# Two-layer hybrid-attention transformer over 256 tokens with split float32 matmuls

A Trainium2 kernel in Tile, and a series of changes to it. Each change is traced through the code, then its result is given.

The kernel keeps 256 tokens of width 1024 in SBUF as `x` and runs two kinds of block, each for `L = 2` layers. Weights arrive as packed slabs through `fetch`, most are split by `split_sb` into a high and a low part, and `mm3` adds three products of the parts into PSUM. `gemm_tok` does this for each of two 128-token tiles in a "g" bank and hands the bank to a callback that scales it and, for some chunks, applies `rope` and transposes the result. `attn` computes masked scores in "s" banks, subtracts row maxima, takes `AF.Exp` on ScalarE, normalises on VectorE and multiplies by the values on TensorE. Tile supplies the semaphores, and each tag has a fixed number of slots: seven for "c", four for "g", three for "s" and one for "p".

## The inputs

The reference program's inputs, by name, type and shape:

~~~text
x: float32 [1, 256, 1024]
positions: int32 [1, 256]
ln1_gain: float32 [2, 1024]
w_in: float32 [2, 1024, 2866]
cmp_pos_k: float32 [2, 32, 64]
cmp_w1_k: float32 [2, 2048, 128]
cmp_w2_k: float32 [2, 128, 64]
cmp_pos_v: float32 [2, 32, 64]
cmp_w1_v: float32 [2, 2048, 128]
cmp_w2_v: float32 [2, 128, 64]
mla_q_norm: float32 [2, 256]
mla_w_uq: float32 [2, 256, 480]
mla_kv_norm: float32 [2, 128]
mla_w_ukv: float32 [2, 128, 640]
ret_gn_gain: float32 [2, 5, 64]
w_out: float32 [2, 1024, 1024]
ln2_gain: float32 [2, 1024]
w_up: float32 [2, 1024, 4096]
w_down: float32 [2, 4096, 1024]
final_gain: float32 [1024]
c_2: float32 [1, 1024]
positions_2: int32 [1, 256]
norm1_w_2: float32 [2, 1024]
norm2_w_2: float32 [2, 1024]
w_ada_2: float32 [2, 1024, 6144]
b_ada_2: float32 [2, 6144]
w_in_2: float32 [2, 1024, 5632]
pool_w_2: float32 [2, 4, 64, 64]
pool_scale_2: float32 [2, 256]
conv_w_2: float32 [2, 3, 256]
q_norm_w_2: float32 [2, 64]
k_norm_w_2: float32 [2, 64]
p_pool_2: float32 [2, 256, 1024]
p_conv_2: float32 [2, 256, 1024]
p_attn_2: float32 [2, 512, 1024]
w_out_2: float32 [2, 1024, 1024]
w_gate_2: float32 [2, 1024, 2816]
w_up_2: float32 [2, 1024, 2816]
w_down_2: float32 [2, 2816, 1024]
~~~

## The kernel

This version passes the check below. Parts that the changes do not touch are left out, as marked.

~~~python
import math
from contextlib import ExitStack
import numpy as np
import concourse.bass as bass
import concourse.tile as tile
from concourse import mybir
F32 = mybir.dt.float32
F32R = mybir.dt.float32r
BF16 = mybir.dt.bfloat16
I32 = mybir.dt.int32
AF = mybir.ActivationFunctionType
OP = mybir.AluOpType
AX = mybir.AxisListType
D = 1024
S = 256
L = 2
KD = D // 128
FF1 = 4096
FF2 = 2816
EPS = 1e-6
HD = 64
ROPE = {"p": (0, 8), "m": (8, 16), "r": (24, 32), "q": (56, 8)}
NF = 64
def _in_cols():
    off = np.cumsum([0, 384, 128, 128, 128, 128, 128, 128, 18, 256, 128, 32, 320, 320, 320, 320])
    (nsa_q, k_cmp, v_cmp, k_slc, v_slc, k_win, v_win, gate, cq, ckv, kpe, rq, rk, rv, rg) = [
        np.arange(a, b) for a, b in zip(off[:-1], off[1:])]
    q = nsa_q.reshape(2, 3, 64).transpose(1, 0, 2).ravel()
    g = gate.reshape(2, 3, 3).transpose(2, 1, 0).ravel()
    chunks = {
        "nq": q,
        "nk": np.concatenate([k_slc, k_win, k_cmp]),
        "nv": np.concatenate([v_slc, v_win, v_cmp]),
        "mla": np.concatenate([cq, ckv, kpe, g]),
        "rq": rq, "rk": rk, "rv": rv, "rg": rg,
    }
    return chunks
IN1 = _in_cols()
def _in2_cols():
    c = {}
    c["pool"] = np.arange(0, 256)
    u, b, cc = np.arange(256, 512), np.arange(512, 768), np.arange(768, 1024)
    c["cv0"] = np.concatenate([u[:128], cc[:128]])
    c["cv1"] = np.concatenate([u[128:], cc[128:]])
    c["cb"] = b
    for i, n in enumerate("qkv"):
        c["a" + n] = np.arange(1024 + 512 * i, 1024 + 512 * (i + 1))
    g = 2560 + np.arange(3072).reshape(3, 8, 128)
    for m in range(0, 8, 2):
        for b in range(3):
            c[f"g{m}{b}"] = np.concatenate([g[b, m], g[b, m + 1]])
    return c
IN2 = _in2_cols()
def _blk(W, cols=None):
    if cols is not None:
        W = W[:, cols]
    K, N = W.shape
    return W.reshape(K // 128, 128, N)
def _slabs(name, K, n, kstep, nstep):
    out = []
    for c0 in range(0, n, nstep):
        for k0 in range(0, K // 128, kstep):
            out.append((name, k0, min(kstep, K // 128 - k0), c0, min(nstep, n - c0)))
    return out
def plan1():
    p = []
    for n in IN1:
        w = len(IN1[n])
        p += _slabs(n, D, w, 8 if w <= 256 else 4, w)
    p += _slabs("w_out", D, D, 2, D)
    p += _slabs("w_up", D, FF1, 8, 256)
    p += _slabs("w_down", FF1, D, 2, D)
    return p
def plan2():
    p = []
    for n in IN2:
        w = len(IN2[n])
        p += _slabs(n, D, w, 8 if w <= 256 else 4, w)
    p += _slabs("p", D, D, 8, 256)
    p += _slabs("w_out", D, D, 2, D)
    p += _slabs("gu", D, 2 * FF2, 8, 256)
    p += _slabs("w_down", FF2, D, 2, D)
    p += _slabs("ada", D, 6 * D, 4, 512)
    return p
def offsets(plan):
    o, at = {}, 0
    for s in plan:
        o[s] = at
        at += s[2] * 128 * s[4]
    return o, at
def pack(plan, mats):
    o, total = offsets(plan)
    out = np.empty(total, np.float32)
    for s in plan:
        name, k0, kk, c0, n = s
        a = mats[name][k0:k0 + kk, :, c0:c0 + n].transpose(1, 0, 2)
        out[o[s]:o[s] + a.size] = a.ravel()
    return out
# ... lines 99 to 137 left out
def _cat(parts):
    o, at = {}, 0
    for k, v in parts.items():
        o[k] = (at, v.shape[1])
        at += v.shape[1]
    return np.ascontiguousarray(np.concatenate(list(parts.values()), axis=1)), o
def _fm(v):
    return np.ascontiguousarray(v.reshape(-1, 128).T)
def _rows(v):
    return np.broadcast_to(v.reshape(1, -1), (128, v.size))
SMALL1 = {"ln1": 8, "ln2": 8, "pos": 32, "w2": 128, "qn": 2, "kvn": 1}
SMALL2 = {"n1": 8, "n2": 8, "b": 48, "pw": 128, "ps": 2, "cw": 6, "qn": 64, "kn": 64}
def _soff(spec):
    o, at = {}, 0
    for k, n in spec.items():
        o[k] = (at, n)
        at += n
    return o, at
def host(inputs):
    I = {k: np.asarray(v) for k, v in inputs.items()}
    A = {}
# ... lines 159 to 165 left out
    for l in range(L):
# ... lines 167 to 187 left out
        for n in IN2:
            m[n] = _blk(I["w_in_2"][l], IN2[n])
        m["p"] = _blk(np.concatenate([I["p_pool_2"][l], I["p_conv_2"][l], I["p_attn_2"][l]], axis=0))
        m["w_out"] = _blk(I["w_out_2"][l])
        gu = np.concatenate([I["w_gate_2"][l].reshape(D, -1, 1, 128), I["w_up_2"][l].reshape(D, -1, 1, 128)], axis=2)
        m["gu"] = _blk(gu.reshape(D, -1))
        m["w_down"] = _blk(I["w_down_2"][l])
# ... lines 195 to 197 left out
        cw = I["conv_w_2"][l].reshape(3, 2, 128).transpose(2, 1, 0).reshape(128, -1)
        sm = {
            "n1": _fm(I["norm1_w_2"][l]), "n2": _fm(I["norm2_w_2"][l]), "b": _fm(I["b_ada_2"][l]),
            "pw": pw, "ps": _fm(I["pool_scale_2"][l]), "cw": cw,
            "qn": _rows(I["q_norm_w_2"][l]), "kn": _rows(I["k_norm_w_2"][l]),
        }
        A[f"s2_{l}"], _ = _cat(sm)
        A[f"b2_{l}"] = I["b_ada_2"][l].reshape(1, 6 * D)
    return {k: np.ascontiguousarray(v) for k, v in A.items()}
class Net:
    def __init__(self, tc, ctx, A, out, dump=None):
        self.tc, self.nc, self.A, self.out = tc, tc.nc, A, out
        self.dump = dump or {}
        pool = lambda n, b, **k: ctx.enter_context(tc.tile_pool(name=n, bufs=b, **k))
        self.cp = pool("cp", 1)
        self.raw = pool("raw", 4)
        self.wp = pool("wp", 3)
        self.ap = pool("ap", 2)
        self.wk = pool("wk", 2)
        self.sm = pool("sm", 2)
        self.ps = pool("ps", 1, space=bass.MemoryType.PSUM)
        self.plans = {1: offsets(plan1())[0], 2: offsets(plan2())[0]}
    def c(self, shape, name):
        return self.wk.tile(shape, F32, name=name, tag="c", bufs=7)
    def big_const(self, k):
        a, n = self.o_cst[k]
        t = self.cp.tile([128, n], F32, name=k, tag="bigc")
        self.nc.sync.dma_start(t, self.A["cst"][:, a:a + n])
        return t
    def bank(self, tag):
        return self.ps.tile([128, 512], F32, name="ps_" + tag, tag=tag, bufs={"g": 4, "s": 3, "p": 1}[tag])
    def fetch(self, name, off, row, n):
        a = self.A[name]
        t = self.raw.tile([128, 2048], F32, name="raw")
        self.nc.sync.dma_start(t[:, :n], bass.AP(tensor=a.tensor, offset=a.offset + off, ap=[[row, 128], [1, n]]))
        return t
    def slab(self, b, l, key, split=True):
        name, k0, kk, c0, n = key
        raw = self.fetch(f"w{b}_{l}", self.plans[b][key], kk * n, kk * n)
        if not split:
            return raw[:, :kk * n].rearrange("p (k n) -> p k n", k=kk)
        hi = self.wp.tile([128, 2048], F32R, name="hi")
        lo = self.wp.tile([128, 2048], F32R, name="lo")
        self.split_sb(raw[:, :kk * n], hi[:, :kk * n], lo[:, :kk * n])
        v = lambda t: t[:, :kk * n].rearrange("p (k n) -> p k n", k=kk)
        return v(hi), v(lo)
    def split_sb(self, src, hi, lo):
        self.nc.scalar.activation(hi, src, AF.Copy)
        self.nc.vector.tensor_tensor(lo, src, hi.bitcast(F32), op=OP.subtract)
    def split_ps(self, ps, hi, lo, scale=None):
        if scale is None:
            self.nc.scalar.activation(hi, ps, AF.Copy)
            self.nc.vector.tensor_tensor(lo, ps, hi.bitcast(F32), op=OP.subtract)
        else:
            self.nc.scalar.activation(hi, ps, AF.Copy, scale=scale)
            self.nc.vector.scalar_tensor_tensor(lo, ps, scale, hi.bitcast(F32), op0=OP.mult, op1=OP.subtract)
    def mm3(self, out, l, r, start, stop):
        mm = self.nc.tensor.matmul
        mm(out, l[0], r[0], start=start, stop=False, skip_group_check=True)
        mm(out, l[0], r[1], start=False, stop=False, skip_group_check=True)
        mm(out, l[1], r[0], start=False, stop=stop, skip_group_check=True)
    def mm(self, out, l, r, start=True, stop=True):
        self.nc.tensor.matmul(out, l, r, start=start, stop=stop, skip_group_check=True)
    def pair(self, name, bufs=None):
        return [self.ap.tile([128, KD, S], F32R, name=name + s, tag="act" + s, bufs=bufs) for s in "hl"]
    def rsqrt(self, ms, n, scale, name):
        nc = self.nc
        v = self.sm.tile([128, 16], F32, name="rs_v")[:, :n]
        i = self.sm.tile([128, 16], I32, name="rs_i")[:, :n]
        y = self.sm.tile([128, 16], F32, name=name, bufs=4)[:, :n]
        a = self.sm.tile([128, 16], F32, name="rs_a")[:, :n]
        nc.vector.tensor_scalar(v, ms, scale, EPS, op0=OP.mult, op1=OP.add)
        nc.vector.tensor_scalar(i, v.bitcast(I32), 1, None, op0=OP.logical_shift_right)
        nc.vector.tensor_scalar(y.bitcast(I32), i, -1.0, 1597463007.0, op0=OP.mult, op1=OP.add)
        nc.vector.tensor_scalar(v, v, -0.5, None, op0=OP.mult)
        for _ in range(3):
            if n == 1:
                nc.vector.scalar_tensor_tensor(a, y, v, y, op0=OP.mult, op1=OP.mult)
            else:
                nc.vector.tensor_tensor(a, y, y, op=OP.mult)
                nc.vector.tensor_tensor(a, a, v, op=OP.mult)
            nc.vector.scalar_tensor_tensor(y, a, 1.5, y, op0=OP.add, op1=OP.mult)
        return y
    def rope(self, x, kind, t, nh, eng=None):
        e = eng or self.nc.vector
        off, nf = ROPE[kind]
        T = self.T
        xv = x.rearrange("p h (two f) -> p h two f", two=2)
        a = self.c([128, 320], "ro_a")[:, :nh * 2 * nf]
        b = self.c([128, 320], "ro_b")[:, :nh * 2 * nf]
        av = a.rearrange("p (h two f) -> p h two f", h=nh, two=2)
        bv = b.rearrange("p (h two f) -> p h two f", h=nh, two=2)
        cc = T[:, t, None, 0:2, off:off + nf].to_broadcast([128, nh, 2, nf])
        ns = T[:, t, None, 2, off:off + nf].to_broadcast([128, nh, nf])
        s = T[:, t, None, 3, off:off + nf].to_broadcast([128, nh, nf])
        e.tensor_tensor(av, xv, cc, op=OP.mult)
        e.tensor_tensor(bv[:, :, 0], xv[:, :, 1], ns, op=OP.mult)
        e.tensor_tensor(bv[:, :, 1], xv[:, :, 0], s, op=OP.mult)
        e.tensor_tensor(xv, av, bv, op=OP.add)
    def setup(self):
        nc, A, cp = self.nc, self.A, self.cp
        self.x = cp.tile([128, 2, D], F32, name="x")
# ... lines 300 to 305 left out
        keep = cp.tile([128, split], F32, name="cst")
# ... lines 307 to 312 left out
        def C(k):
            a, n = o[k]
            return keep[:, a:a + n] if a < split else once[:, a - split:a - split + n]
# ... lines 316 to 320 left out
        self.identb = cp.tile([128, 128], BF16, name="identb")
        self.maskb = cp.tile([128, 128], BF16, name="maskb")
        nc.vector.tensor_copy(self.identb, self.ident)
        nc.vector.tensor_copy(self.maskb, C("mask"))
        self.ones = cp.tile([128, 128], F32, name="ones")
        nc.vector.memset(self.ones, 1.0)
        posi = cp.tile([128, 2, 2], I32, name="posi")
# ... lines 328 to 330 left out
        pos = cp.tile([128, 2, 2], F32, name="posf")
        nc.vector.tensor_copy(pos, posi)
        wk = self.wk
        ang = wk.tile([128, 2, NF], F32, name="su0", tag="c", bufs=7)
        r = wk.tile([128, 2, NF], F32, name="su1", tag="c", bufs=7)
        k = wk.tile([128, 2, NF], F32, name="su2", tag="c", bufs=7)
# ... lines 337 to 351 left out
        self.T = cp.tile([128, 2, 4, NF], F32, name="T")
# ... lines 353 to 361 left out
        for l in range(L):
            for lst, nm, oo, nn in ((self.s1, "s1", o1, n1), (self.s2, "s2", o2, n2)):
                t = cp.tile([128, nn], F32, name=f"{nm}_{l}")
                nc.sync.dma_start(t, A[f"{nm}_{l}"])
                lst.append({k: t[:, a:a + n] for k, (a, n) in oo.items()})
        cv = cp.tile([128, 8], F32, name="cv")
        ct = cp.tile([128, 8], F32, name="ct")
        self.csil = cp.tile([128, 8], F32, name="csil")
# ... lines 370 to 373 left out
        self.kcb = cp.tile([128, 2, 16], F32, name="kcb")
        nc.vector.memset(self.kcb, 0.0)
        self.hid = cp.tile([128, 4, 2, 16], F32, name="hid")
        nc.vector.memset(self.hid, 0.0)
    def sumsq(self, t):
        ss = self.sm.tile([128, 2], F32, name="ss")
        junk = self.c([128, 512], "junk")
        for c in range(2):
            self.nc.scalar.activation(junk, self.x[:, t, c * 512:(c + 1) * 512], AF.Square, accum_out=ss[:, c:c + 1])
        s = self.sm.tile([128, 1], F32, name="ss1")
        self.nc.vector.tensor_tensor(s, ss[:, 0:1], ss[:, 1:2], op=OP.add)
        return s
    def rstd(self, t, name):
        return self.rsqrt(self.sumsq(t), 1, 1.0 / D, name)
    def raw_T(self, h, gain, t):
        nc = self.nc
        for c in range(2):
            p = self.bank("s").rearrange("p (k n) -> p k n", k=4)
            for k in range(4):
                nc.tensor.transpose(p[:, k], self.x[:, t, (c * 4 + k) * 128:(c * 4 + k + 1) * 128], self.ident)
            for k in range(4):
                kk = c * 4 + k
                sl = slice(t * 128, (t + 1) * 128)
                self.split_ps(p[:, k], h[0][:, kk, sl], h[1][:, kk, sl], scale=gain[:, kk:kk + 1])
    def mod_T(self, h, a, sh, rs, t):
        nc = self.nc
        xs = self.wk.tile([128, D], F32, name="xs", tag="qkT", bufs=1)
        nc.vector.tensor_scalar(xs, self.x[:, t], rs, None, op0=OP.mult)
        for c in range(2):
            p = self.bank("s").rearrange("p (k n) -> p k n", k=4)
            f = self.c([128, 4, 128], "f512")
            for k in range(4):
                nc.tensor.transpose(p[:, k], xs[:, (c * 4 + k) * 128:(c * 4 + k + 1) * 128], self.ident)
            for k in range(4):
                kk = c * 4 + k
                nc.scalar.activation(f[:, k], p[:, k], AF.Identity, scale=a[:, kk:kk + 1], bias=sh[:, kk:kk + 1])
            hv = h[0][:, c * 4:(c + 1) * 4, t * 128:(t + 1) * 128]
            lv = h[1][:, c * 4:(c + 1) * 4, t * 128:(t + 1) * 128]
            nc.vector.tensor_copy(hv, f)
            nc.vector.tensor_tensor(lv, f, hv.bitcast(F32), op=OP.subtract)
    def gemm_tok(self, b, l, name, h, post):
        keys = [k for k in self.plans[b] if k[0] == name]
        n = keys[0][4]
        W = [(k, self.slab(b, l, k)) for k in keys]
        for t in range(2):
            p = self.bank("g")
            sl = slice(t * 128, (t + 1) * 128)
            for key, w in W:
                for k in range(key[2]):
                    kk = key[1] + k
                    self.mm3(p[:, :n], (h[0][:, kk, sl], h[1][:, kk, sl]), (w[0][:, k], w[1][:, k]),
                             kk == 0, kk == KD - 1)
            post(t, p)
    def gemm_feat(self, w, h, cols, out, start=True, stop=True):
        for k in range(KD):
            self.mm3(out, (w[0][:, k, cols], w[1][:, k, cols]), (h[0][:, k], h[1][:, k]), start and k == 0,
                     stop and k == KD - 1)
    def acc_tok(self):
        return [[self.bank("g") for _ in range(2)] for _ in range(2)]
    def down(self, acc, parts, first, last):
        for t in range(2):
            sl = slice(t * 128, (t + 1) * 128)
            for c in range(2):
                for i, (h, w) in enumerate(parts):
                    for k in range(2):
                        self.mm3(acc[t][c], (h[0][:, k, sl], h[1][:, k, sl]),
                                 (w[0][:, k, c * 512:(c + 1) * 512], w[1][:, k, c * 512:(c + 1) * 512]),
                                 first and i == 0 and k == 0, last and i == len(parts) - 1 and k == 1)
    def attn(self, units, O, gate=None, first=True, last=True, scale=None):
        nc = self.nc
        nu = len(units)
        nm = self.sm.tile([128, 2, 3], F32, name="nm")
        su = self.sm.tile([128, 2, 2], F32, name="su")
        P = self.wk.tile([128, 2, 384], F32, name="P", bufs=2)
        sc = []
        for u, (q, k, v, row) in enumerate(units):
            p = self.bank("s")
            self.mm(p[:, 0:128], q[:, 0:128], k[:, 0:128], True, False)
            self.mm(p[:, 0:128], self.identb, self.maskb, False, True)
            self.mm(p[:, 128:384], q[:, 128:256], k, True, False)
            self.mm(p[:, 256:384], self.identb, self.maskb, False, True)
            nc.vector.tensor_reduce(nm[:, u], p[:, 0:384].rearrange("p (b n) -> p b n", b=3), axis=AX.X, op=OP.max,
                                    negate=True)
            sc.append(p)
        nc.vector.tensor_tensor(nm[:, :nu, 1], nm[:, :nu, 1], nm[:, :nu, 2], op=OP.min)
        for u, p in enumerate(sc):
            nc.scalar.activation(P[:, u, 0:128], p[:, 0:128], AF.Exp, bias=nm[:, u, 0:1], accum_out=su[:, 0, u:u + 1])
            nc.scalar.activation(P[:, u, 128:384], p[:, 128:384], AF.Exp, bias=nm[:, u, 1:2],
                                 accum_out=su[:, 1, u:u + 1])
        r = self.sm.tile([128, 2, 2], F32, name="rr")
        nc.vector.tensor_scalar(r[:, :, :nu], su[:, :, :nu], 1e-30, None, op0=OP.max)
        nc.vector.reciprocal(r[:, :, :nu], r[:, :, :nu])
        if gate is not None:
            nc.vector.tensor_tensor(r[:, :, :nu], r[:, :, :nu], gate, op=OP.mult)
        for u, (q, k, v, row) in enumerate(units):
            nc.vector.tensor_scalar(P[:, u, 0:128], P[:, u, 0:128], r[:, 0, u:u + 1], None, op0=OP.mult)
            nc.vector.tensor_scalar(P[:, u, 128:384], P[:, u, 128:384], r[:, 1, u:u + 1], None, op0=OP.mult)
            pt = self.bank("p")
            for j in range(3):
                nc.tensor.transpose(pt[:, j * 128:(j + 1) * 128], P[:, u, j * 128:(j + 1) * 128], self.ident)
            PT = self.wk.tile([128, 384], F32, name="PT", bufs=2)
            nc.scalar.activation(PT, pt[:, :384], AF.Copy)
            self.mm(O[row:row + 64, 0:256], v[0], PT[:, 0:256], first, False)
            self.mm(O[row:row + 64, 128:256], v[1], PT[:, 256:384], False, last)
    def mod_begin(self, l):
        cp = self.cp
        m = {
            "fm": cp.tile([128, 32], F32, name=f"modfm{l}"),
            "g1": cp.tile([128, D], F32, name="g1b", tag="g1b"),
            "g2": cp.tile([128, D], F32, name="g2b", tag="g2b"),
        }
        return m
    def mod_chunk(self, l, m, ch):
# ... lines 487 to 489 left out
        for half in range(2):
            w = self.slab(2, l, ("ada", half * 4, 4, ch * 512, 512), split=False)
            for k in range(4):
                kk = half * 4 + k
                cs = self.csil[:, kk:kk + 1]
                if kk == 0:
                    nc.vector.tensor_scalar(acc, w[:, k], cs, None, op0=OP.mult)
                else:
                    nc.vector.scalar_tensor_tensor(acc, w[:, k], cs, acc, op0=OP.mult, op1=OP.add)
        p = self.bank("p")
        if piece in (2, 5):
            dst = m["g1" if piece == 2 else "g2"][:, c0:c0 + 512]
            a = self.A[f"b2_{l}"]
            nc.sync.dma_start(dst, bass.AP(tensor=a.tensor, offset=a.offset + ch * 512, ap=[[0, 128], [1, 512]]))
            self.mm(p, self.ones, acc)
            nc.vector.tensor_tensor(dst, p, dst, op=OP.add)
# ... lines 506 to 510 left out
    def mod_end(self, l, m):
        nc = self.nc
        s = self.s2[l]
        a = self.cp.tile([128, 2, 8], F32, name=f"moda{l}")
        fm = m["fm"].rearrange("p (i k) -> p i k", i=4)
        for i, n in ((0, "n1"), (1, "n2")):
            nc.vector.scalar_tensor_tensor(a[:, i], fm[:, 2 * i + 1], 1.0, s[n], op0=OP.add, op1=OP.mult)
        m["a1"], m["a2"], m["sh1"], m["sh2"] = a[:, 0], a[:, 1], fm[:, 0], fm[:, 2]
    def layer1(self, l, fill):
# ... lines 520 to 523 left out
        for t in range(2):
            self.raw_T(h, s["ln1"], t)
            rs.append(self.rstd(t, "rst"))
        mix = self.pair("mix")
        ts = lambda t: slice(t * 128, (t + 1) * 128)
        qkT = wk.tile([128, 5, S], F32, name="qkT", bufs=1)
        qT, kT = qkT[:, 0:3], qkT[:, 3:5]
        nv = wk.tile([128, 2, 256], F32, name="nv", bufs=1)
        X = [self.c([128, 2, 128], f"X{kv}") for kv in range(2)]
        G = wk.tile([128, 2, 18], F32, name="G", bufs=1)
        def post_nq(t, p):
            a = self.c([128, 384], "nq")
            nc.scalar.activation(a, p[:, :384], AF.Copy, scale=rs[t])
            self.rope(a.rearrange("p (h d) -> p h d", d=HD)[:, :, 0:16], "p", t, 6)
            pt = self.bank("p").rearrange("p (k n) -> p k n", k=4)
            for j in range(3):
                nc.tensor.transpose(pt[:, j], a[:, j * 128:(j + 1) * 128], self.ident)
            nc.scalar.activation(qT[:, :, ts(t)], pt[:, 0:3], AF.Copy, scale=0.125)
        def pairs_T(a, kv, t):
            pt = self.bank("p").rearrange("p (k n) -> p k n", k=4)
            two = self.c([128, 2, 2, 64], "two")
            av = a.rearrange("p (g d) -> p g d", g=2)
            for z in range(2):
                nc.gpsimd.tensor_copy(two[:, :, z], av)
            for g in range(2):
                nc.tensor.transpose(pt[:, g], two[:, g].rearrange("p z d -> p (z d)"), self.ident)
            for lp in range(2):
                pr = slice(lp * 64, lp * 64 + 64)
                src = pt[pr, 0:2].rearrange("p g (m two) -> p g m two", two=2)[:, :, :, lp]
                (nc.vector.tensor_copy if lp else nc.scalar.copy)(X[kv][pr, :, t * 64:(t + 1) * 64], src)
        def post_nk(t, p):
            a = self.c([128, 384], "nk")
            nc.scalar.activation(a, p[:, :384], AF.Copy, scale=rs[t])
            self.rope(a.rearrange("p (h d) -> p h d", d=HD)[:, :, 0:16], "p", t, 6)
            pt = self.bank("p").rearrange("p (k n) -> p k n", k=4)
            for j in range(2):
                nc.tensor.transpose(pt[:, j], a[:, j * 128:(j + 1) * 128], self.ident)
            nc.vector.tensor_copy(kT[:, :, ts(t)], pt[:, 0:2])
            pairs_T(a[:, 256:384], 0, t)
        def post_nv(t, p):
            nc.scalar.activation(nv[:, t], p[:, :256], AF.Copy, scale=rs[t])
            a = self.c([128, 128], "vcmp")
            nc.scalar.activation(a, p[:, 256:384], AF.Copy, scale=rs[t])
            pairs_T(a, 1, t)
        self.gemm_tok(1, l, "nq", h, post_nq)
        self.gemm_tok(1, l, "nk", h, post_nk)
        self.gemm_tok(1, l, "nv", h, post_nv)
        mqT = wk.tile([96, 5, S], F32, name="mqT", bufs=1)
        mkT = wk.tile([96, 5, S], F32, name="mkT", bufs=1)
        mv = wk.tile([128, 2, 320], F32, name="mv", bufs=1)
        mw = self.fetch(f"mw_{l}", 0, 1600, 1600)
        uq = mw[:, :960].rearrange("p (k n) -> p k n", k=2)
        ukv = mw[:, 960:1600]
        def post_mla(t, p):
            a = self.c([128, 434], "mla")
            nc.scalar.activation(a, p[:, :434], AF.Copy, scale=rs[t])
            nc.scalar.activation(G[:, t], a[:, 416:434], AF.Tanh, scale=0.5)
            nc.vector.tensor_scalar(G[:, t], G[:, t], 0.5, 0.5, op0=OP.mult, op1=OP.add)
            ms = self.sm.tile([128, 2], F32, name="mss")
            junk = self.c([128, 512], "junk")
            nc.scalar.activation(junk[:, :256], a[:, 0:256], AF.Square, accum_out=ms[:, 0:1])
            nc.scalar.activation(junk[:, 256:384], a[:, 256:384], AF.Square, accum_out=ms[:, 1:2])
            nc.vector.tensor_scalar(ms[:, 0:1], ms[:, 0:1], 0.5, None, op0=OP.mult)
            r = self.rsqrt(ms, 2, 1.0 / 128, "mrs")
            rq = self.sm.tile([128, 1], F32, name="mrq")
            nc.vector.tensor_scalar(rq, r[:, 0:1], 96.0 ** -0.5, None, op0=OP.mult)
            self.rope(a[:, None, 384:416], "m", t, 1)
            pt = self.bank("p").rearrange("p (k n) -> p k n", k=4)
            cT = self.c([128, 3, 128], "cT")
            for j in range(3):
                nc.tensor.transpose(pt[:, j], a[:, j * 128:(j + 1) * 128], self.ident)
                gain = s["qn"][:, j:j + 1] if j < 2 else s["kvn"]
                nc.scalar.activation(cT[:, j], pt[:, j], AF.Copy, scale=gain)
            q = self.c([128, 5, 96], "mq")
            pq = self.bank("s")
            for j in range(2):
                self.mm(pq[:, :480], cT[:, j], uq[:, j], j == 0, j == 1)
            nc.scalar.activation(q, pq[:, :480].rearrange("p (h d) -> p h d", h=5), AF.Copy, scale=rq)
            self.rope(q[:, :, 64:96], "m", t, 5)
            k = self.c([128, 5, 96], "mk")
            pk = self.bank("s")
            self.mm(pk[:, :320], cT[:, 2], ukv[:, 0:320])
            nc.scalar.activation(k[:, :, 0:64], pk[:, :320].rearrange("p (h d) -> p h d", h=5), AF.Copy,
                                 scale=r[:, 1:2])
            nc.gpsimd.tensor_copy(k[:, :, 64:96], a[:, None, 384:416].to_broadcast([128, 5, 32]))
            pv = self.bank("s")
            self.mm(pv[:, :320], cT[:, 2], ukv[:, 320:640])
            nc.vector.tensor_scalar(mv[:, t], pv[:, :320], r[:, 1:2], None, op0=OP.mult)
            for src, dst in ((q, mqT), (k, mkT)):
                for h0 in (0, 3):
                    n = min(3, 5 - h0)
                    pt = self.bank("p").rearrange("p (k n) -> p k n", k=4)
                    for j in range(n):
                        nc.tensor.transpose(pt[:96, j], src[:, h0 + j], self.ident)
                    nc.vector.tensor_copy(dst[:, h0:h0 + n, ts(t)], pt[:96, 0:n])
        self.gemm_tok(1, l, "mla", h, post_mla)
        hp = self.bank("s")
        for kv in range(2):
            cw = self.fetch(f"cw1_{l}", kv * 2048, 4096, 2048).rearrange("p (j n) -> p j n", j=16)
            XX = self.c([128, 2, 2, 128], "XX")
            for z in range(2):
                at = (kv * 2 + z) * 8
                pos = s["pos"][:, None, at:at + 8].to_broadcast([128, 32, 8])
                nc.vector.tensor_tensor(XX[:, z].rearrange("p g (n j) -> p (g n) j", j=8),
                                        X[kv].rearrange("p g (n j) -> p (g n) j", j=8), pos, op=OP.add)
# ... lines 629 to 638 left out
        nc.vector.tensor_scalar(g1, g1, 0.044715, 1.0, op0=OP.mult, op1=OP.add)
        nc.vector.tensor_tensor(g1, g1, g0, op=OP.mult)
        nc.scalar.activation(g1, g1, AF.Tanh, scale=math.sqrt(2 / math.pi))
        nc.vector.tensor_scalar(g1, g1, 0.5, 0.5, op0=OP.mult, op1=OP.add)
        for kv in range(2):
            nc.vector.tensor_tensor(self.hid[:, kv, :, 0:15], g1[:, kv], g0[:, kv], op=OP.mult)
        nc.vector.tensor_copy(self.hid[:, 2:4], self.hid[:, None, 1].to_broadcast([128, 2, 2, 16]))
        kp = self.bank("p")
        for g in range(2):
            self.mm(kp[g * 64:(g + 1) * 64, 0:16], s["w2"][:, 0:64], self.hid[:, 0, g])
            nc.scalar.copy(self.kcb[g * 64:(g + 1) * 64, g], kp[g * 64:(g + 1) * 64, 0:16])
        self.mm(kp[0:96, 64:128], self.hid[:, 1:4].rearrange("p r g n -> p (r g n)"), s["w2"][:, 64:128])
        vcb = self.c([96, 2, 64], "vcb")
        for g in range(2):
            nc.vector.tensor_scalar(vcb[:, g], kp[0:96, 64:128], self.bm[0:96, g:g + 1], None, op0=OP.mult)
        sp = self.bank("s")
        for t in range(2):
            for r in range(3):
                at = (t * 3 + r) * 32
                self.mm(sp[:, at:at + 32], qT[:, r, ts(t)], self.kcb.rearrange("p g n -> p (g n)"))
        sc = self.c([128, 2, 6, 16], "sc")
        mx = self.sm.tile([128, 2, 6], F32, name="cmx")
        for t in range(2):
            nc.vector.tensor_tensor(sc[:, t], sp[:, t * 96:(t + 1) * 96].rearrange("p (h n) -> p h n", h=6),
                                    self.cneg[:, t, None].to_broadcast([128, 6, 16]), op=OP.add)
        nc.vector.tensor_reduce(mx, sc, axis=AX.X, op=OP.max)
        scf, mxf = sc.rearrange("p t h n -> p (t h) n"), mx.rearrange("p t h -> p (t h)")
        bc = lambda a: a[:, :, None].to_broadcast([128, 12, 16])
        nc.vector.tensor_tensor(scf, scf, bc(mxf), op=OP.subtract)
        nc.scalar.activation(sc, sc, AF.Exp)
        for t in range(2):
            nc.vector.tensor_tensor(sc[:, t], sc[:, t], self.cok[:, t, None].to_broadcast([128, 6, 16]), op=OP.mult)
        nc.vector.tensor_reduce(mx, sc, axis=AX.X, op=OP.add)
        nc.vector.tensor_scalar(mx, mx, 1e-30, None, op0=OP.max)
        nc.vector.reciprocal(mx, mx)
        nc.vector.tensor_tensor(mx, mx, G[:, :, 0:6], op=OP.mult)
        nc.vector.tensor_tensor(scf, scf, bc(mxf), op=OP.mult)
        pt = self.bank("p")
        for t in range(2):
            nc.tensor.transpose(pt[0:96, ts(t)], sc[:, t].rearrange("p h n -> p (h n)"), self.ident)
        pcT = self.c([96, S], "pcT")
        nc.scalar.copy(pcT, pt[0:96, 0:S])
        vcf = vcb.rearrange("p g d -> p (g d)")
        for r in range(3):
            O = self.bank("s")
            self.mm(O[:, 0:S], vcf[r * 32:(r + 1) * 32, :], pcT[r * 32:(r + 1) * 32], True, False)
            for br in range(2):
                units = []
                for g in range(2):
                    v = [nv[:, t, br * 128 + g * 64:br * 128 + g * 64 + 64] for t in range(2)]
                    units.append((qT[g * 64:(g + 1) * 64, r], kT[g * 64:(g + 1) * 64, br], v, g * 64))
                at = (br + 1) * 6 + r * 2
                self.attn(units, O, gate=G[:, :, at:at + 2], first=False, last=br == 1)
            self.split_ps(O[:, 0:S], mix[0][:, r], mix[1][:, r])
        for h0 in (0, 2, 4):
            O = self.bank("s")
            n = min(2, 5 - h0)
            units = []
            for u in range(n):
                hh = h0 + u
                v = [mv[:, t, hh * 64:(hh + 1) * 64] for t in range(2)]
                units.append((mqT[:, hh], mkT[:, hh], v, u * 64))
            self.attn(units, O)
            pr = slice(0, n * 64)
            self.split_ps(O[pr, 0:S], mix[0][pr, 3 + h0 // 2], mix[1][pr, 3 + h0 // 2])
        rt = wk.tile([128, 2, 3, S], F32, name="rt", bufs=1)
        rT = {"rq": rt[:, 0], "rk": rt[:, 1]}
        rv = wk.tile([128, 2, 320], F32, name="rv", bufs=1)
        gg = wk.tile([128, 2, 320], F32, name="gg", bufs=1)
        gn = self.c([128, 320], "gn")
        a = self.A[f"gn_{l}"]
        nc.sync.dma_start(gn, bass.AP(tensor=a.tensor, offset=a.offset, ap=[[0, 128], [1, 320]]))
        def post_r(n):
            def post(t, p):
                a = self.c([128, 320], n)
                nc.scalar.activation(a, p[:, :320], AF.Copy, scale=rs[t])
                self.rope(a.rearrange("p (h d) -> p h d", d=HD), "r", t, 5)
                pt = self.bank("p").rearrange("p (k n) -> p k n", k=4)
                for j in range(3):
                    w = min(128, 320 - j * 128)
                    nc.tensor.transpose(pt[:w, j], a[:, j * 128:j * 128 + w], self.ident)
                nc.vector.tensor_copy(rT[n][:, 0:2, ts(t)], pt[:, 0:2])
                nc.scalar.copy(rT[n][0:64, 2, ts(t)], pt[0:64, 2])
            return post
        def post_rv(t, p):
            nc.scalar.activation(rv[:, t], p[:, :320], AF.Copy, scale=rs[t])
        def post_rg(t, p):
            th, gs = self.c([128, 320], "th"), self.c([128, 320], "gs")
            nc.scalar.activation(gs, p[:, :320], AF.Copy, scale=rs[t])
            nc.scalar.activation(th, gs, AF.Tanh, scale=0.5)
            nc.vector.scalar_tensor_tensor(th, th, 1.0, gs, op0=OP.add, op1=OP.mult)
            nc.vector.scalar_tensor_tensor(gg[:, t], th, 0.5, gn, op0=OP.mult, op1=OP.mult)
        self.gemm_tok(1, l, "rq", h, post_r("rq"))
        self.gemm_tok(1, l, "rk", h, post_r("rk"))
        self.gemm_tok(1, l, "rv", h, post_rv)
        self.gemm_tok(1, l, "rg", h, post_rg)
        ro = [self.bank("s") for _ in range(2)]
        for hh in range(5):
# ... lines 737 to 741 left out
            sd = wk.tile([128, 384], F32, name="sd", tag="PT", bufs=2)
# ... lines 743 to 748 left out
        for t in range(2):
            st = self.sm.tile([128, 5, 6], F32, name="st")
            mvr = self.sm.tile([128, 5, 2], F32, name="mvr")
# ... lines 752 to 768 left out
        W = [self.slab(1, l, ("w_out", k0, 2, 0, D)) for k0 in (0, 2)]
# ... lines 770 to 776 left out
        for t in range(2):
# ... lines 778 to 782 left out
            q = self.sm.tile([128, 1], F32, name="rsq")
# ... lines 784 to 788 left out
        for u in range(nu):
# ... lines 790 to 794 left out
            hid = [self.ap.tile([128, 2, S], F32R, name="hid" + z, bufs=2) for z in "hl"]
# ... lines 796 to 810 left out
    def between(self):
        nc = self.nc
        fg = self.wk.tile([128, D], F32, name="xs", tag="qkT", bufs=1)
        a = self.A["fg"]
        nc.sync.dma_start(fg, bass.AP(tensor=a.tensor, offset=a.offset, ap=[[0, 128], [1, D]]))
        for t in range(2):
            r = self.rstd(t, "rst")
            nc.vector.scalar_tensor_tensor(self.x[:, t], self.x[:, t], r, fg, op0=OP.mult, op1=OP.mult)
    def layer2(self, l, m, fill):
# ... lines 820 to 825 left out
        T = {n: wk.tile([128, 4, S], F32, name=n + "a", tag="m" + n + "T", bufs=1) for n in "qk"}
        av = wk.tile([128, 2, 512], F32, name="av", tag="rt", bufs=1)
        def post_qk(n):
            def post(t, p):
# ... lines 830 to 832 left out
                ss = self.sm.tile([128, 8], F32, name="qss")
# ... lines 834 to 847 left out
        for j in range(4):
            O = self.bank("s")
# ... lines 850 to 856 left out
        def feat2(name):
            w = self.slab(2, l, (name, 0, 8, 0, 256))
            p = self.bank("g")
            for i in range(2):
                self.gemm_feat(w, h, slice(i * 128, (i + 1) * 128), p[:, i * S:(i + 1) * S])
            return p.rearrange("p (i n) -> p i n", i=2)
        p = feat2("pool")
        cs = lambda n: self.c([128, 2, 272], n)
        U, B = cs("U"), cs("B")
        PP = self.c([128, 2, S], "PP")
# ... lines 867 to 909 left out
        for mm in range(0, 8, 2):
# ... lines 911 to 928 left out
            mg = [self.ap.tile([128, 2, S], F32R, name="hid" + z, bufs=2) for z in "hl"]
# ... lines 930 to 944 left out
        for u in range(nu):
            hid = [self.ap.tile([128, 2, S], F32R, name="hid" + z, bufs=2) for z in "hl"]
# ... lines 947 to 963 left out
    def residual(self, acc, g):
        nc = self.nc
        for t in range(2):
            for c in range(2):
                cs = slice(c * 512, (c + 1) * 512)
                tmp = self.c([128, 512], "rtmp")
                nc.vector.tensor_tensor(tmp, acc[t][c], g[:, cs], op=OP.mult)
                nc.vector.tensor_tensor(self.x[:, t, cs], tmp, self.x[:, t, cs], op=OP.add)
# ... lines 972 to 991 left out
def build(tc, A, out, dump=None):
    with ExitStack() as ctx:
        Net(tc, ctx, A, out, dump).run()
def kernel(**inputs):
    import concourse.bacc as bacc
    from concourse.bass_utils import run_bass_kernel_spmd
    arrays = host(inputs)
    nc = bacc.Bacc("TRN2", target_bir_lowering=False, num_devices=1)
    A = {k: nc.dram_tensor(f"in_{k}", v.shape, mybir.dt.from_np(v.dtype), kind="ExternalInput").ap()
         for k, v in arrays.items()}
    out = nc.dram_tensor("out_0_dram", (S, D), F32, kind="ExternalOutput").ap()
    with tile.TileContext(nc) as tc:
        build(tc, A, out)
    r = run_bass_kernel_spmd(nc, [{f"in_{k}": v for k, v in arrays.items()}], core_ids=[0])
    return r.results[0]["out_0_dram"].reshape(1, S, D)
~~~

## The check

Each version is built for the chip and then run in the instruction-level simulator with its race detector on. The run must end, and the outputs must be finite and agree with the reference within bounds. A version can fail by a data race (a PSUM bank conflict among them), a semaphore race, a deadlock, NaN or inf, wrong values, a read of memory that it has not written, or a refusal by the build. The simulator fills memory that was never written with NaN and refuses most reads of bytes that still belong to an earlier tile. Tile gives a tile its slot at its first write; tiles of one tag take their slots in the order in which the code first writes them, while other ready work may be reordered; a deadlock over slots is found when the kernel is built.

## Change 1, to the kernel above

~~~diff
--- before.py
+++ after.py
@@ -30,8 +30,8 @@
     chunks = {
         "nq": q,
         "nk": np.concatenate([k_slc, k_win, k_cmp]),
-        "nv": np.concatenate([v_slc, v_win, v_cmp]),
-        "mla": np.concatenate([cq, ckv, kpe, g]),
+        "nv": np.concatenate([v_slc, v_win, v_cmp, g]),
+        "mla": np.concatenate([cq, ckv, kpe]),
         "rq": rq, "rk": rk, "rv": rv, "rg": rg,
     }
     return chunks
~~~

The change moves the eighteen gate columns `g` from the end of the `mla` weight chunk to the end of the `nv` chunk, leaving `post_nv` and `post_mla` as they are. Two things are to be checked: whether the wider `nv` slabs still fit the 2048-column `raw`, `hi` and `lo` tiles, and whether `gemm_tok` writes every column of `p` that `post_mla` reads.

With `g` at its end, `IN1["nv"]` has 3 * 128 + 18 = 402 columns, and `IN1["mla"]` keeps 256 + 128 + 32 = 416. Both exceed 256, so `plan1` cuts each with a kstep of 4: two slabs of 4 * 402 = 1608 columns and two of 4 * 416 = 1664. Each is below 2048, so the `raw`, `hi` and `lo` tiles hold them. `post_nv` still reads `p[:, :256]` and `p[:, 256:384]`, so the gate columns 384 to 401 are written there and never read.

For `mla`, `gemm_tok` takes `n = keys[0][4]`, now 416, and every `mm3` call writes `p[:, :n]`. `post_mla` opens with `nc.scalar.activation(a, p[:, :434], AF.Copy, scale=rs[t])`. Columns 416 to 433 of that "g" tile have no writer, so 18 of the 434 columns are uninitialised when ScalarE reads them, first at `t = 0` of layer 0.

Those 18 columns are `a[:, 416:434]`, the source of `G[:, t]`. On a chip the gates would come from whatever the bank held before.

Verdict: it reads memory that it has not written, or goes out of bounds.

Result: the version read memory that it had not written, or went out of bounds.

~~~text
RuntimeError: Attempt to read data for psum tensor ps_g_530 (id: 19) accessed memory that's partially uninitialized
~~~

## Change 2, to the kernel above

~~~diff
--- before.py
+++ after.py
@@ -690,6 +690,53 @@
                 at = (br + 1) * 6 + r * 2
                 self.attn(units, O, gate=G[:, :, at:at + 2], first=False, last=br == 1)
             self.split_ps(O[:, 0:S], mix[0][:, r], mix[1][:, r])
+        mqT = wk.tile([96, 5, S], F32, name="mqT", bufs=1)
+        mkT = wk.tile([96, 5, S], F32, name="mkT", bufs=1)
+        mv = wk.tile([128, 2, 320], F32, name="mv", bufs=1)
+        mw = self.fetch(f"mw_{l}", 0, 1600, 1600)
+        uq = mw[:, :960].rearrange("p (k n) -> p k n", k=2)
+        ukv = mw[:, 960:1600]
+        def post_mla(t, p):
+            a = self.c([128, 416], "mla")
+            nc.scalar.activation(a, p[:, :416], AF.Copy, scale=rs[t])
+            ms = self.sm.tile([128, 2], F32, name="mss")
+            junk = self.c([128, 512], "junk")
+            nc.scalar.activation(junk[:, :256], a[:, 0:256], AF.Square, accum_out=ms[:, 0:1])
+            nc.scalar.activation(junk[:, 256:384], a[:, 256:384], AF.Square, accum_out=ms[:, 1:2])
+            nc.vector.tensor_scalar(ms[:, 0:1], ms[:, 0:1], 0.5, None, op0=OP.mult)
+            r = self.rsqrt(ms, 2, 1.0 / 128, "mrs")
+            rq = self.sm.tile([128, 1], F32, name="mrq")
+            nc.vector.tensor_scalar(rq, r[:, 0:1], 96.0 ** -0.5, None, op0=OP.mult)
+            self.rope(a[:, None, 384:416], "m", t, 1)
+            pt = self.bank("p").rearrange("p (k n) -> p k n", k=4)
+            cT = self.c([128, 3, 128], "cT")
+            for j in range(3):
+                nc.tensor.transpose(pt[:, j], a[:, j * 128:(j + 1) * 128], self.ident)
+                gain = s["qn"][:, j:j + 1] if j < 2 else s["kvn"]
+                nc.scalar.activation(cT[:, j], pt[:, j], AF.Copy, scale=gain)
+            q = self.c([128, 5, 96], "mq")
+            pq = self.bank("s")
+            for j in range(2):
+                self.mm(pq[:, :480], cT[:, j], uq[:, j], j == 0, j == 1)
+            nc.scalar.activation(q, pq[:, :480].rearrange("p (h d) -> p h d", h=5), AF.Copy, scale=rq)
+            self.rope(q[:, :, 64:96], "m", t, 5)
+            k = self.c([128, 5, 96], "mk")
+            pk = self.bank("s")
+            self.mm(pk[:, :320], cT[:, 2], ukv[:, 0:320])
+            nc.scalar.activation(k[:, :, 0:64], pk[:, :320].rearrange("p (h d) -> p h d", h=5), AF.Copy,
+                                 scale=r[:, 1:2])
+            nc.gpsimd.tensor_copy(k[:, :, 64:96], a[:, None, 384:416].to_broadcast([128, 5, 32]))
+            pv = self.bank("s")
+            self.mm(pv[:, :320], cT[:, 2], ukv[:, 320:640])
+            nc.vector.tensor_scalar(mv[:, t], pv[:, :320], r[:, 1:2], None, op0=OP.mult)
+            for src, dst in ((q, mqT), (k, mkT)):
+                for h0 in (0, 3):
+                    n = min(3, 5 - h0)
+                    pt = self.bank("p").rearrange("p (k n) -> p k n", k=4)
+                    for j in range(n):
+                        nc.tensor.transpose(pt[:96, j], src[:, h0 + j], self.ident)
+                    nc.vector.tensor_copy(dst[:, h0:h0 + n, ts(t)], pt[:96, 0:n])
+        self.gemm_tok(1, l, "mla", h, post_mla)
         for h0 in (0, 2, 4):
             O = self.bank("s")
             n = min(2, 5 - h0)
~~~

The change adds, between the two attention loops of `layer1`, a further MLA projection with its own `mqT`, `mkT`, `mv` and a `post_mla` without the gate; the earlier one stays. Two things are to be checked: whether the single-slot tiles `mqT`, `mkT` and `mv` can be taken again there without a circular wait, and whether `h`, `rs` and the "c" slots are still available to the added `gemm_tok`.

`mqT`, `mkT` and `mv` each have one slot. In the printed lines the first tiles are touched only by the two calls of the earlier `post_mla`, which write them; the attention code before the insertion uses `qT`, `kT`, `nv`, `vcf` and `pcT`. The second tiles' first writes therefore wait for those earlier writes alone, and none of these waits for anything in the added block. The names then stand for the second tiles, which both values of `t` and both `h0` groups fill before the MLA loop reads them.

`h` and `rs` stay live, since the "rq" to "rg" calls read them later. The added `rsqrt` uses "mrs", not "rst". The "c" tiles `X`, `vcb` and `pcT` have had their last reads, and `post_mla` needs at most five at once: `a`, `cT`, `q` and the two of `rope`, against seven. `mw` and two slabs use three of four `raw` slots, and the split slabs two of three `hi` and `lo` slots.

`gemm_tok` writes 434 columns and the callback reads 416. `G` keeps the gates from the earlier call.

Verdict: it passes the check.

Result: the version passed the check.

## Change 3, to the kernel above

~~~diff
--- before.py
+++ after.py
@@ -442,24 +442,22 @@
     def attn(self, units, O, gate=None, first=True, last=True, scale=None):
         nc = self.nc
         nu = len(units)
-        nm = self.sm.tile([128, 2, 3], F32, name="nm")
+        Sa, Sb = self.bank("s"), self.bank("s")
+        nm = self.sm.tile([128, 2, 2], F32, name="nm")
         su = self.sm.tile([128, 2, 2], F32, name="su")
         P = self.wk.tile([128, 2, 384], F32, name="P", bufs=2)
-        sc = []
         for u, (q, k, v, row) in enumerate(units):
-            p = self.bank("s")
-            self.mm(p[:, 0:128], q[:, 0:128], k[:, 0:128], True, False)
-            self.mm(p[:, 0:128], self.identb, self.maskb, False, True)
-            self.mm(p[:, 128:384], q[:, 128:256], k, True, False)
-            self.mm(p[:, 256:384], self.identb, self.maskb, False, True)
-            nc.vector.tensor_reduce(nm[:, u], p[:, 0:384].rearrange("p (b n) -> p b n", b=3), axis=AX.X, op=OP.max,
-                                    negate=True)
-            sc.append(p)
-        nc.vector.tensor_tensor(nm[:, :nu, 1], nm[:, :nu, 1], nm[:, :nu, 2], op=OP.min)
-        for u, p in enumerate(sc):
-            nc.scalar.activation(P[:, u, 0:128], p[:, 0:128], AF.Exp, bias=nm[:, u, 0:1], accum_out=su[:, 0, u:u + 1])
-            nc.scalar.activation(P[:, u, 128:384], p[:, 128:384], AF.Exp, bias=nm[:, u, 1:2],
-                                 accum_out=su[:, 1, u:u + 1])
+            self.mm(Sa[:, u * 128:(u + 1) * 128], q[:, 0:128], k[:, 0:128], True, False)
+            self.mm(Sa[:, u * 128:(u + 1) * 128], self.identb, self.maskb, False, True)
+        for u, (q, k, v, row) in enumerate(units):
+            self.mm(Sb[:, u * 256:(u + 1) * 256], q[:, 128:256], k, True, False)
+            self.mm(Sb[:, u * 256 + 128:(u + 1) * 256], self.identb, self.maskb, False, True)
+        for t, (s, n) in enumerate(((Sa, 128), (Sb, 256))):
+            nc.vector.tensor_reduce(nm[:, t, :nu], s[:, :nu * n].rearrange("p (u n) -> p u n", u=nu), axis=AX.X,
+                                    op=OP.max, negate=True)
+            for u in range(nu):
+                nc.scalar.activation(P[:, u, t * 128:t * 128 + n], s[:, u * n:(u + 1) * n], AF.Exp,
+                                     bias=nm[:, t, u:u + 1], accum_out=su[:, t, u:u + 1])
         r = self.sm.tile([128, 2, 2], F32, name="rr")
         nc.vector.tensor_scalar(r[:, :, :nu], su[:, :, :nu], 1e-30, None, op0=OP.max)
         nc.vector.reciprocal(r[:, :, :nu], r[:, :, :nu])
~~~

The change makes `attn` gather the scores of all units by query half in two banks, `Sa` and `Sb`, with one maximum reduction per bank. Two things are to be checked: whether `O`, `Sa` and `Sb` together fit the three "s" banks at every call, and whether each unit's finished scores survive the next unit's `start=True` matmul in the same bank.

In the compressed loop `O` is one "s" tile, so `Sa` and `Sb` bring the count to three of three; each MLA call also has one `O`. A second `attn` on the same `O` takes its banks once the first call's Exp activations have read theirs, and those need no further "s" slot. The slots suffice.

`start=True` clears the written-bits of the bank and leaves the data, as the Trainium skill's PSUM page states. Unit 0's score and mask matmuls both stand before unit 1's start, and nothing adds to its columns afterwards, so its scores survive.

The units of the compressed loop carry `qT[g * 64:(g + 1) * 64, r]`. Their stationary operands start at partition 0 and at partition 64: two row tiles, each writing 128 columns on all partitions of `Sa`. The same page says software must synchronise such writes. The first other engine to touch `Sa` is VectorE in `tensor_reduce`, after both loops. Between the two score matmuls stands only unit 0's mask matmul, also on PE. No wait separates them, so unit 1's write to `Sa[:, 128:256]` races with unit 0's.

Verdict: it fails with a data race.

Result: the version failed with a data race.

~~~text
PsumBankConflict: PSUM bank conflict (core 0): PE WRITE(ps_s_830) and the earlier PE WRITE(ps_s_830) both use PSUM bank 2, partitions 0-31, and nothing orders them: the earlier instruction is PE instruction #401 and engine PE is only synchronized with PE instructions through #399. PSUM collision: two Tensor Engine matmuls from different row tiles (stationary operands at SBUF partitions 0 and 64, tiling mode 64x128) write the same PSUM bank quadrant (partitions 0-127 and 0-127) without ordering. The PE array runs different row tiles of one tiling mode concurrently; on trn2 this is NRT error 1004 (PSUM_COLLISION) at 4 or more fp32 columns per matmul and silently wrong sums at 1-2 columns. Order the two with a semaphore wait, or put them on different banks. (neuron-cc's scheduler fences such pairs, in a pass concourse does not run; Tile serializes the accesses to each PSUM bank.)
[cut]
~~~

## Change 4, to the kernel above

~~~diff
--- before.py
+++ after.py
@@ -562,9 +562,11 @@
             pairs_T(a[:, 256:384], 0, t)
         def post_nv(t, p):
             nc.scalar.activation(nv[:, t], p[:, :256], AF.Copy, scale=rs[t])
-            a = self.c([128, 128], "vcmp")
-            nc.scalar.activation(a, p[:, 256:384], AF.Copy, scale=rs[t])
-            pairs_T(a, 1, t)
+            a = self.c([128, 146], "vcmp")
+            nc.scalar.activation(a, p[:, 256:402], AF.Copy, scale=rs[t])
+            pairs_T(a[:, 0:128], 1, t)
+            nc.scalar.activation(G[:, t], a[:, 128:146], AF.Tanh, scale=0.5)
+            nc.vector.tensor_scalar(G[:, t], G[:, t], 0.5, 0.5, op0=OP.mult, op1=OP.add)
         self.gemm_tok(1, l, "nq", h, post_nq)
         self.gemm_tok(1, l, "nk", h, post_nk)
         self.gemm_tok(1, l, "nv", h, post_nv)
~~~

The change makes `post_nv` copy columns 256 to 402 of `p` and compute `G[:, t]` from the last eighteen, leaving `IN1` and `post_mla` as they are. Two things are to be checked: whether the `nv` matmuls write columns 384 to 402 of `p` before `post_nv` reads them, and whether `G` holds the gate values when `attn` and the compressed branch read it.

`IN1["nv"]` is still `np.concatenate([v_slc, v_win, v_cmp])`, which is 3 * 128 = 384 columns. `gemm_tok` takes that width as `n`, and all its `mm3` calls write `p[:, :n]`, so the "g" tile is written in columns 0 to 383. `post_nv` first reads `p[:, :256]`, which is complete. Its next read is `nc.scalar.activation(a, p[:, 256:402], AF.Copy, scale=rs[t])`: 146 columns, of which the last 18, columns 384 to 401, have no writer in this tile. The read breaks there, at `t = 0` of layer 0.

`G` itself would end up right. The `mla` call follows the `nv` call, and `post_mla` writes all of `G[:, t]` again from `a[:, 416:434]`, which 434 written columns cover. The compressed branch and `attn` read `G` only after that. The 18 stray columns reach only `a[:, 128:146]` and the overwritten `G`, while `pairs_T` receives `a[:, 0:128]`.

A chip would read leftover PSUM data and discard it, so only the simulator's rule on unwritten memory is broken, and that rule stops the version.

Verdict: it reads memory that it has not written, or goes out of bounds.

Result: the version read memory that it had not written, or went out of bounds.

~~~text
RuntimeError: Attempt to read data for psum tensor ps_g_441 (id: 15) accessed memory that's partially uninitialized
~~~
